# A change to a kernel

A Trainium2 kernel in Tile. Each change is traced through the code before it is run; then its result is given, and at the end why.

## The inputs

From the reference program:

~~~python
D_MODEL = 2048
BATCH = 1
SEQ = 256
DEPTH = 1
GRID_W = 64
CTX_LEN = 256
HEAD_DIM = 128
N_Q_HEADS = 16
N_KV_HEADS = 4
Q_PER_KV = N_Q_HEADS // N_KV_HEADS
WINDOW = 128
BLOCK = 128
ROPE_THETA = 10000.0
GLA_HEADS = 4
GLA_DK = D_MODEL // 2 // GLA_HEADS
GLA_DV = D_MODEL // GLA_HEADS
GLA_LOWRANK = 16
GLA_GATE_NORM = 16.0
GLA_CHUNK = 64
D_FF = 5632
CONV_W = 3
EPS = 1e-6
ATTN_WIDTH = N_Q_HEADS * HEAD_DIM
KV_WIDTH = N_KV_HEADS * HEAD_DIM
GLA_K_WIDTH = GLA_HEADS * GLA_DK
GLA_V_WIDTH = GLA_HEADS * GLA_DV
IN_SPLITS = (ATTN_WIDTH, KV_WIDTH, KV_WIDTH, GLA_K_WIDTH, GLA_K_WIDTH, GLA_V_WIDTH, GLA_V_WIDTH,
             GLA_LOWRANK, GLA_LOWRANK, D_MODEL, D_MODEL)
IN_WIDTH = sum(IN_SPLITS)
kernel_name = "hybrid_swa_gla_convffn_prefix_dit"
_drawn_inputs = setup_inputs
def setup_inputs(seed: int = 0) -> dict:
    key = jax.random.key(seed)
    ks = jax.random.split(key, 24)
    D, L = D_MODEL, DEPTH
    def nrm(k, shape, s):
        return jax.random.normal(k, shape, jnp.float32) * s
    return {
        "x": nrm(ks[0], (BATCH, SEQ, D), 1.0),
        "c": nrm(ks[1], (BATCH, D), 1.0),
        "ctx": nrm(ks[2], (BATCH, CTX_LEN, D), 1.0),
        "c_ctx": nrm(ks[3], (D,), 1.0),
        "w_mod": nrm(ks[4], (L, D, 6 * D), 0.5 * D ** -0.5),
        "b_mod": nrm(ks[5], (L, 6 * D), 0.02),
        "g_mix": 1.0 + nrm(ks[6], (L, D), 0.05),
        "w_in": nrm(ks[7], (L, D, IN_WIDTH), D ** -0.5),
        "q_norm": 1.0 + nrm(ks[8], (L, HEAD_DIM), 0.05),
        "k_norm": 1.0 + nrm(ks[9], (L, HEAD_DIM), 0.05),
        "attn_sink": nrm(ks[10], (L, N_Q_HEADS), 0.5),
        "w_gate_f": nrm(ks[11], (L, GLA_LOWRANK, GLA_K_WIDTH), GLA_LOWRANK ** -0.5),
        "b_gate_f": nrm(ks[12], (L, GLA_K_WIDTH), 0.1),
        "w_gate_b": nrm(ks[13], (L, GLA_LOWRANK, GLA_K_WIDTH), GLA_LOWRANK ** -0.5),
        "b_gate_b": nrm(ks[14], (L, GLA_K_WIDTH), 0.1),
        "gla_norm": 1.0 + nrm(ks[15], (L, GLA_DV), 0.05),
        "w_attn_o": nrm(ks[16], (L, ATTN_WIDTH, D), ATTN_WIDTH ** -0.5),
        "w_gla_o": nrm(ks[17], (L, GLA_V_WIDTH, D), GLA_V_WIDTH ** -0.5),
        "w_out": nrm(ks[18], (L, D, D), D ** -0.5),
        "g_ffn": 1.0 + nrm(ks[19], (L, D), 0.05),
        "w_up": nrm(ks[20], (L, D, 2 * D_FF), D ** -0.5),
        "conv_w": nrm(ks[21], (L, CONV_W, 2 * D_FF), CONV_W ** -0.5),
        "conv_b": nrm(ks[22], (L, 2 * D_FF), 0.02),
        "w_down": nrm(ks[23], (L, D_FF, D), D_FF ** -0.5),
    }
def setup_inputs(seed=0):
    import zlib
    import numpy as np
    out = dict(_drawn_inputs(seed))
    spreads = {}
    factors = {'b_mod': 2.771,
     'g_mix': 4.929,
     'q_norm': 8.0,
     'k_norm': 8.0,
     'attn_sink': 8.0,
     'w_gate_f': 3.885,
     'b_gate_f': 8.0,
     'w_gate_b': 4.315,
     'b_gate_b': 8.0,
     'gla_norm': 8.0,
     'g_ffn': 3.663,
     'conv_b': 8.0}
    for name, (base, spread) in spreads.items():
        noise = np.random.default_rng([zlib.crc32(name.encode()), seed]).standard_normal(out[name].shape)
        drawn = base * np.exp(spread * noise) if base else spread * noise
        out[name] = __import__('jax').numpy.asarray(drawn.astype(out[name].dtype))
    for name, factor in factors.items():
        out[name] = (out[name] * factor).astype(out[name].dtype)
    return out
~~~

## The kernel

This version passes the check below. Parts that the changes do not touch are left out, as marked.

~~~python
from contextlib import ExitStack
import numpy as np
import concourse.bass as bass
import concourse.tile as tile
from concourse import mybir
F32 = mybir.dt.float32
F32R = mybir.dt.float32r
U8 = mybir.dt.uint8
AF = mybir.ActivationFunctionType
ALU = mybir.AluOpType
AX = mybir.AxisListType
PSUM = bass.MemoryType.PSUM
P = 128
D = 2048
T = 256
KT = D // P
HD = 128
GRID_W = 64
EPS = 1e-6
NEG = -3.0e38
ORDERED = (mybir.EngineType.PE, mybir.EngineType.DVE, mybir.EngineType.Activation)
QA, KA, VA, QB, KB, VB, RB = 0, 2048, 2560, 3072, 4096, 5120, 7168
LR, GA, GB = 9216, 9248, 11296
LEAD = 4
NCOL = 128 + 4 * 88 + 16
WARM = (0, 8, 4, 3, 8)
MODB = [(t, 1) for t in range(4)] + [(t, 2) for t in range(4, 16, 2)]
DFF = 5632
SCALE = HD ** -0.5
def layer_kernel(ctx, tc, A, out):
    nc = tc.nc
    V, S, G, PE = nc.vector, nc.scalar, nc.gpsimd, nc.tensor
    pool = lambda *a, **k: ctx.enter_context(tc.tile_pool(*a, **k))
    cst = pool(name="cst", bufs=1)
    big = pool(name="big", bufs=16)
    wr = pool(name="wr", bufs=7)
    wh = pool(name="wh", bufs=3)
    f2 = pool(name="f2", bufs=1)
    sm = pool(name="sm", bufs=4)
    dram = pool(name="dram", bufs=1, space=bass.MemoryType.DRAM)
    acc = pool(name="acc", bufs=4, space=PSUM)
    ps = pool(name="ps", bufs=1, space=PSUM)
    w_in = A["w_in"][0]
    w_mod = A["w_mod"][0]
    F2_BUFS = {"fa": 4, "fb": 4, "fc": 6, "mod": 2}
    def M(name, shape, dt=F32):
        return big.tile(shape, dt, name=name, tag="M")
    def W2(tag, name, shape, dt=F32):
        return f2.tile(shape, dt, name=name, tag=tag, bufs=F2_BUFS[tag])
    def bank(name, shape=(P, 512), side=False):
        return ps.tile(list(shape), F32, name=name, tag="side" if side else "main", bufs=3 if side else 1)
    def split(hi, lo, src):
        S.activation(hi, src, AF.Copy)
        V.tensor_tensor(lo, src, hi.bitcast(F32), op=ALU.subtract)
    last, pin = [None], [None]
    def mm(*a, **k):
        last[0] = PE.matmul(*a, **k).ins
    def after(i):
        if pin[0] is not None:
            tc.add_manual_dep(i.ins, pin[0].name, mybir.DependencyInfo(
                mybir.DependencyClass.NoSync, mybir.DependencyReason.DATA), reason="place among the products")
        return i
    def mm_b(*a, **k):
        return after(PE.matmul(*a, **k))
    def turn_b(*a):
        return after(PE.transpose(*a))
    def here():
        return len(nc.cur_bb.bb.instructions)
    def in_order(start):
        before = {}
        for i in nc.cur_bb.bb.instructions[start:]:
            if i.engine in ORDERED:
                if i.engine in before:
                    tc.add_manual_dep(i, before[i.engine].name, mybir.DependencyInfo(
                        mybir.DependencyClass.NoSync, mybir.DependencyReason.DATA), reason="order of the program")
                before[i.engine] = i
    chain = [None]
    def load(dst, src):
        d = nc.sync.dma_start(dst, src).ins
        if chain and chain[-1] is None:
            chain[:] = [d]
        elif chain:
            tc.add_manual_dep(d, chain[-1].name, mybir.DependencyInfo(
                mybir.DependencyClass.NoSync, mybir.DependencyReason.DATA), reason="order of loads")
            chain[:] = [d]
        return d
    S.preload_act_table_set("natural_log_exp_and_others")
    cT = sm.tile([P, KT, 2], F32, name="cT", tag="t128", bufs=2)
    nc.scalar.dma_start(cT, A["k_cT"])
    sel = cst.tile([P, 34], F32, name="sel")
    nc.scalar.dma_start(sel, A["k_sel"])
    cols = cst.tile([P, NCOL], F32, name="cols")
    nc.scalar.dma_start(cols[:, 0:112], A["k_cols"][:, 0:112])
    ident = cst.tile([P, P], F32, name="ident")
    lmask = cst.tile([P, 7, P], U8, name="lmask")
    sink = cst.tile([P, 16], F32, name="sink")
    ones = cst.tile([P, P], F32, name="ones")
    cS = W2("fb", "cS", [P, KT, 32])
    ccol = cst.tile([P, KT], F32, name="ccol")
    bmod, gmix, gffn = cols[:, 0:96], cols[:, 96:112], cols[:, 112:128]
    cw0, cw1, cw2, cb = (cols[:, 128 + 88 * i:216 + 88 * i] for i in range(4))
    nbg = cols[:, 480:496]
    bsc1 = cst.tile([P, KT], F32, name="bsc1")
    bg_steps = []
    bg_rate = [0.0, 0.0]
    beside = []
    later = []
    count = [0]
    def defer(n, fn):
        later.append([n, fn])
    def flush():
        while later:
            later.pop(0)[1]()
    def tick():
        pin[0] = last[0]
        count[0] += 1
        for e in later:
            e[0] -= 1
        due = [e for e in later if e[0] < 0]
        later[:] = [e for e in later if e[0] >= 0]
        for e in due:
            e[1]()
        if beside:
            beside[2] += beside[1]
            while beside[2] >= 1.0:
                beside[2] -= 1.0
                next(beside[0], None)
        pace()
        pin[0] = None
    def pace():
        bg_rate[1] += bg_rate[0]
        while bg_rate[1] >= 1.0 and bg_steps:
            bg_rate[1] -= 1.0
            bg_steps.pop(0)()
    opening = [True]
    def wload(src):
        n = src.shape[0] // P
        raw = wr.tile([P, 2, 512], F32, name="raw", tag="raw")
        load(raw[:, 0:n, :], src.rearrange("(c p) d -> p c d", p=P))
        return raw
    def wsplit(src, raw=None):
        raw = raw or wload(src)
        with tc.high_priority():
            hi = wh.tile([P, 2, 512], F32R, name="whi", tag="whi")
            lo = wh.tile([P, 2, 512], F32R, name="wlo", tag="wlo")
            n = src.shape[0] // P
            split(hi[:, 0:n, :], lo[:, 0:n, :], raw[:, 0:n, :])
        return hi, lo
    def proj_nat(w, r0, c0, kts, lhs, evac, get=wsplit, spare=0, banks=None):
        go = banks is None
        if go:
            banks = [bank("acx", side=True) if i < spare else acc.tile([P, 512], F32, name="acc", tag="acc")
                     for i in range(len(lhs))]
        for k0 in kts[::2]:
            tick()
            nk = min(2, kts[-1] + 1 - k0)
            hi, lo = get(w[r0 + k0 * P:r0 + (k0 + nk) * P, c0:c0 + 512])
            for i, l in enumerate(lhs):
                for k in range(nk):
                    kt = k0 + k
                    ahi, alo = l(kt)
                    mm(banks[i], ahi, hi[:, k, :], start=(go and kt == kts[0]), stop=False)
                    mm(banks[i], alo, hi[:, k, :], start=False, stop=False)
            if opening[0]:
                pace()
            for i, l in enumerate(lhs):
                for k in range(nk):
                    kt = k0 + k
                    mm(banks[i], l(kt)[0], lo[:, k, :], start=False, stop=(evac is not None and kt == kts[-1]))
        if evac is None:
            return banks
        for i in range(len(lhs)):
            evac(i, banks[i])
    def proj_T(w, c0, kts, rhs, evac, get=wsplit, banks=None, spare=(), nf=4):
        n = len(rhs)
        per = 2 // n
        go = banks is None
        if go:
            banks = [bank("acx", side=True) if i in spare else acc.tile([P, 512], F32, name="acc", tag="acc")
                     for i in range(nf // per)]
        for k0 in kts[::2]:
            tick()
            nk = min(2, kts[-1] + 1 - k0)
            hi, lo = get(w[k0 * P:(k0 + nk) * P, c0:c0 + 512])
            for part in range(2):
                if part and opening[0]:
                    pace()
                for f in range(nf):
                    for k in range(nk):
                        kt = k0 + k
                        w_ = (lo if part else hi)[:, k, f * P:(f + 1) * P]
                        for i, r in enumerate(rhs):
                            b = (f % per) if n == 1 else i
                            o = banks[f // per][:, b * T:(b + 1) * T]
                            ahi, alo = r(kt)
                            mm(o, w_, ahi, start=(go and kt == kts[0] and b == 0 and part == 0),
                                      stop=(evac is not None and kt == kts[-1] and part == 1), skip_group_check=True)
                            if part == 0:
                                mm(o, w_, alo, start=False, stop=False, skip_group_check=True)
        if evac is None:
            return banks
        for i in range(len(banks)):
            evac(i, banks[i])
    def proj_pair(w, c0, kts, pair, banks, evac):
        for k0 in kts[::2]:
            tick()
            nk = min(2, kts[-1] + 1 - k0)
            hi, lo = wsplit(w[k0 * P:(k0 + nk) * P, c0:c0 + 512])
            for f in range(4):
                for k in range(nk):
                    mm(banks[f], hi[:, k, f * P:(f + 1) * P], pair(k0 + k),
                              start=(k0 + k == kts[0]), stop=False, skip_group_check=True)
            for f in range(4):
                for k in range(nk):
                    mm(banks[f][:, 0:T], lo[:, k, f * P:(f + 1) * P], pair(k0 + k)[:, 0, :],
                              start=False, stop=(k0 + k == kts[-1]), skip_group_check=True)
        for f in range(4):
            evac(f, banks[f])
    ALL = list(range(KT))
    def mod_both(b):
# ... lines 221 to 225 left out
        def get(i):
            raw = M("mraw", [P, nk, w])
            load(raw, src[i].rearrange("p (k w) -> p k w", k=nk))
            raws.append(raw)
        def step(i):
            if i == 0:
                a.append(bank(f"pm{b}", (P, w), side=True))
            for k in range(nk):
                kt = i * nk + k
                q = 32 * (kt % 4)
                PE.matmul(a[0][q:q + 32, :], cS[:, kt, :], raws[i][:, k, :], start=(kt < 4), stop=(kt >= 12))
            if i == 16 // nk - 1:
                copy()
        def copy():
            tr.append(W2("fb", "mtr", [P, w]))
            S.activation(tr[0], a[0], AF.Copy)
        def fold():
            pc = bank(f"pcol{b}", (P, 2, n, 2))
            for part in range(2):
                for j in range(n):
                    PE.matmul(pc[:, part, j, :], tr[0][:, (part * n + j) * P:(part * n + j + 1) * P], sel[:, 0:2],
                              start=True, stop=True)
            for part, dst, add in ((0, shift1, bmod), (1, scale1, bsc1)):
                V.tensor_tensor(dst[:, :, t0:t0 + n], pc[:, part].rearrange("p n s -> p s n"),
                                add[:, t0:t0 + n].unsqueeze(1).to_broadcast([P, 2, n]), op=ALU.add)
            d = scale1[:, :, t0:t0 + n]
            V.tensor_tensor(d, d, gmix[:, t0:t0 + n].unsqueeze(1).to_broadcast([P, 2, n]), op=ALU.mult)
        n_ = 16 // nk
        return [lambda i=i: get(i) for i in range(n_)], [lambda i=i: step(i) for i in range(n_)] + [fold]
    def matvec(parts, put=lambda fn: defer(3, fn)):
        seq = [(part, j, k0) for part in parts for j in range(part[4]) for k0 in range(0, KT, 2)]
        raws, a = {}, []
        def get(i):
            if i < len(seq) and i not in raws:
                (w, c0, _, _, _, _), j, k0 = seq[i]
                raws[i] = wload(w[k0 * P:k0 * P + 256, c0 + j * 512:c0 + (j + 1) * 512])
        def step(i):
# ... lines 263 to 275 left out
            if k0 == KT - 2:
                tr = W2("mod", "mtr", [P, 16, 32])
                V.transpose(tr.rearrange("p a c -> p (a c)"), a[0])
                rs = sm.tile([P, 16], F32, name="mrs", tag="mrs", bufs=2)
                V.tensor_reduce(rs, tr, op=ALU.add, axis=AX.X)
                def out():
                    pc = bank("pcl", (32, 16))
                    mm_b(pc, sel[:, 0:32], rs, start=True, stop=True)
                    pv = pc.rearrange("p (a b) -> p b a", b=4)
                    d = dst[:, 4 * j:4 * j + 4]
                    for b4 in range(4):
                        V.tensor_copy(d[32 * b4:32 * b4 + 32, :], pv[:, b4, :])
                    if b0 is not None:
                        V.tensor_tensor(d, d, bmod[:, b0 + j * 4:b0 + j * 4 + 4], op=ALU.add)
                put(out)
        return [lambda i=i: step(i) for i in range(len(seq))]
    def rows_from_cols(name, col):
        pt = bank("pt_" + name, (KT, P), side=True)
        turn_b(pt, col, ident)
        row = sm.tile([KT, P], F32, name="row", tag="t128", bufs=2)
        S.activation(row, pt, AF.Copy)
        d = dram.tile([KT, P], F32, name="d" + name)
        G.dma_start(d, row)
        r = M(name, [P, D])
        G.dma_start(r, d.rearrange("k p -> (k p)").partition_broadcast(P))
        return r
    shift1 = cst.tile([P, 2, KT], F32, name="shift1")
    scale1 = cst.tile([P, 2, KT], F32, name="scale1")
    shift2 = cst.tile([P, KT], F32, name="shift2")
    scale2 = cst.tile([P, KT], F32, name="scale2")
    gcol1 = cst.tile([P, KT], F32, name="gcol1")
    gcol2 = cst.tile([P, KT], F32, name="gcol2")
    s2w = cst.tile([P, 4], F32, name="s2w")
    def rms_scale(ss, n, shape):
        v = sm.tile(shape, F32, name="msq", tag="msq")
        r = sm.tile(shape, F32, name="rstd", tag="rstd")
        t = sm.tile(shape, F32, name="newt", tag="newt")
        V.tensor_scalar(v, ss, 1.0 / n, EPS, op0=ALU.mult, op1=ALU.add)
        S.activation(r, v, AF.Ln)
        S.activation(r, r, AF.Exp, scale=-0.5)
        V.tensor_tensor(t, r, r, op=ALU.mult)
        V.tensor_tensor(t, t, v, op=ALU.mult)
        V.tensor_scalar(t, t, -0.5, 1.5, op0=ALU.mult, op1=ALU.add)
        V.tensor_tensor(r, r, t, op=ALU.mult)
        return r
    def token_rows(tag, name, cols):
        pr = bank("pr", (P, T), side=True)
        for t in range(2):
            dg = sm.tile([P, P], F32, name="dg", tag="t128", bufs=2)
            V.tensor_scalar(dg, ident, cols[:, t:t + 1], None, op0=ALU.mult)
            PE.matmul(pr[:, t * P:(t + 1) * P], ones[:, 0:P], dg, start=True, stop=True)
        r = W2(tag, name, [P, T])
        S.activation(r, pr, AF.Copy)
        return r
    groups = MODB
    xr, rrow1 = [], []
    def load_tokens(s):
        for h in range(2):
            xr.append(M(f"xr{s}{h}", [P, 8, T]))
            for q in (0, 4):
                load(xr[-1][:, q:q + 4, :], A["k_cxT" if s else "k_xT"][h, :, q:q + 4, :])
    def token_sum(s, q, to):
        x_ = xr[2 * s + q // 2][:, 4 * (q % 2):4 * (q % 2) + 4, :]
        sq = wr.tile([P, 4, T], F32, name="sq4", tag="raw")
        S.activation(sq, x_, AF.Square)
        V.tensor_tensor(sq[:, 0:2, :], sq[:, 0:2, :], sq[:, 2:4, :], op=ALU.add)
        for k in range(2):
            PE.matmul(to, ones[:, 0:P], sq[:, k, :], start=(q == 0 and k == 0), stop=(q == 3 and k == 1))
        warm(WARM[0])
    cold = []
    def warm(n):
        if not cold:
            cold.append(acc.tile([P, 512], F32, name="warm", tag="acc"))
        for _ in range(n):
            PE.matmul(cold[0][:, 0:P], ones[:, 0:P], ones[:, 0:P], start=True, stop=True)
    def token_factors(s, ps_):
        vt = W2("fb", "vt", [P, 2, T])
        v, t = vt[:, 0, :], vt[:, 1, :]
        r = W2("fa", f"rrow{s}", [P, T])
        V.tensor_scalar(v, ps_, 1.0 / D, EPS, op0=ALU.mult, op1=ALU.add)
        S.activation(r, v, AF.Ln)
        S.activation(r, r, AF.Exp, scale=-0.5)
        yield
        V.tensor_tensor(t, r, r, op=ALU.mult)
        V.tensor_tensor(t, t, v, op=ALU.mult)
        V.tensor_scalar(t, t, -0.5, 1.5, op0=ALU.mult, op1=ALU.add)
        V.tensor_tensor(r, r, t, op=ALU.mult)
        rrow1.append(r)
    def h_tok(s, t):
        return lambda kt: (hh[s][kt // 8][:, kt % 8, t * P:(t + 1) * P],
                           hl[s][kt // 8][:, kt % 8, t * P:(t + 1) * P])
    def h_all(s):
        return lambda kt: (hh[s][kt // 8][:, kt % 8, :], hl[s][kt // 8][:, kt % 8, :])
    h_x = [h_tok(0, 0), h_tok(0, 1)]
    h_xc = h_x + [h_tok(1, 0), h_tok(1, 1)]
    def affine_split(hi, lo, xk, row, scale, shift):
        V.scalar_tensor_tensor(xk, xk, scale, row, op0=ALU.mult, op1=ALU.mult)
        S.activation(hi, xk, AF.Identity, bias=shift)
        V.scalar_tensor_tensor(lo, xk, shift, hi.bitcast(F32), op0=ALU.add, op1=ALU.subtract)
    def affine_group(ss, t0, n):
        los = []
        for kt in range(t0, t0 + n):
            for s in ss:
                if kt % 8 == 0:
                    hh[s].append(M(f"h{s}{kt // 8}hi", [P, 8, T], F32R))
                    hl[s].append(M(f"h{s}{kt // 8}lo", [P, 8, T], F32R))
                xk = xr[2 * s + kt // 8][:, kt % 8, :]
                hi, lo = hh[s][kt // 8][:, kt % 8, :], hl[s][kt // 8][:, kt % 8, :]
                sh = shift1[:, s, kt:kt + 1]
                V.scalar_tensor_tensor(xk, xk, scale1[:, s, kt:kt + 1], rrow1[s], op0=ALU.mult, op1=ALU.mult)
                S.activation(hi, xk, AF.Identity, bias=sh)
                los.append((lo, xk, sh, hi))
        for lo, xk, sh, hi in los:
            V.scalar_tensor_tensor(lo, xk, sh, hi.bitcast(F32), op0=ALU.add, op1=ALU.subtract)
    def add_to(dst, first):
        def evac(i, b):
            if first:
                if i % 2:
                    V.tensor_copy(dst(i), b)
                else:
                    S.activation(dst(i), b, AF.Copy)
            else:
                V.tensor_tensor(dst(i), dst(i), b, op=ALU.add)
        return evac
    hh, hl = [[], []], [[], []]
    mods = [mod_both(b) for b in range(len(MODB))]
    of_group = [[b for b, (t, _) in enumerate(MODB) if t0 <= t < t0 + n] for t0, n in groups]
    def prep(g):
        out = []
        for b in of_group[g]:
            gets, steps = mods[b]
            t, n = MODB[b]
            for i, f in enumerate(steps):
                out.append([gets[i] if i < len(gets) and b > 2 else None, f])
            out.append([None, lambda t=t, n=n: affine_group((0, 1), t, n)])
        gets = [o[0] for o in out if o[0]]
        lead = gets[:LEAD]
        rest = gets[LEAD:]
        todo = [lambda: [f() for f in lead]]
        for o in out:
            todo.append(lambda o=o, f=(rest.pop(0) if o[0] and rest else None): ((f and f()), o[1]()))
        return todo
    qb0 = [W2("fc", "qb0", [P, 512]) for _ in range(4)]
    kbt = M("kb0", [P, 4, 512])
    vb0 = M("vb0", [P, 4, 512])
    C0 = {"Q": QB, "Q0": QB, "Q1": QB + 512, "K": KB, "V": VB}
    runs, chunks = [], []
    for gi, (t0, n) in enumerate(groups):
        run = ["Q", "K", "V"] if n == 1 else ["Q0", "Q1", "K", "V"]
        runs.append(run[::-1] if gi % 2 else run)
        if n == 1:
            chunks.extend([(t0, 0), (t0, 1)][::-1 if gi % 2 else 1])
        else:
            chunks.extend([w_in[t0 * P:t0 * P + 256, C0[b]:C0[b] + 512] for b in runs[-1]])
    loaded, ready = [], []
    def fetch(n=1):
        for _ in range(n):
            if not chunks:
                return
            src = chunks.pop(0)
            if isinstance(src, tuple):
                kt, p = src
                raw = wr.tile([P, 2, 512], F32, name="raw", tag="raw")
                rows = w_in[kt * P:(kt + 1) * P]
                if p == 0:
                    load(raw.rearrange("p a b -> p (a b)"), rows[:, QB:QB + 1024])
                else:
                    load(raw[:, 0, :], rows[:, KB:KB + 512])
                    load(raw[:, 1, :], rows[:, VB:VB + 512])
                loaded.append(raw)
            else:
                loaded.append(wload(src))
    def halve():
        if loaded:
            raw = loaded.pop(0)
            hi = wh.tile([P, 2, 512], F32R, name="whi", tag="whi")
            lo = wh.tile([P, 2, 512], F32R, name="wlo", tag="wlo")
            split(hi, lo, raw)
            ready.append((hi, lo))
    def take(_=None):
        fetch()
        halve()
        return ready.pop(0)
    def take_one():
        pair = []
        def kv(i):
            def get(_):
                if not pair:
                    pair.append(take())
                return tuple(x[:, i:i + 1, :] for x in pair[0])
            return get
        return {"Q": lambda _: tuple(x.rearrange("p (o a) b -> p o (a b)", o=1) for x in take()),
                "K": kv(0), "V": kv(1)}
    opened = here()
    V.memset(ones, 1.0)
    V.memset(cS, 0.0)
    warm(WARM[1])
    ec = sm.tile([P, KT, 2], F32, name="ec", tag="t128", bufs=2)
    S.activation(ec, cT, AF.Exp, scale=-1.0)
    V.tensor_scalar(ec, ec, 1.0, None, op0=ALU.add)
    V.reciprocal(ec, ec)
    V.tensor_tensor(cS[:, :, 0:2], cT, ec, op=ALU.mult)
    load_tokens(0)
    load_tokens(1)
    for f in mods[0][0]:
        f()
    fetch(1)
    load(ident, A["k_ident"])
    load(cols[:, 112:NCOL], A["k_cols"][:, 112:NCOL])
    fetch(1)
    for f in mods[1][0]:
        f()
    fetch(2)
    load(lmask, A["k_lmask"])
    load(sink, A["attn_sink"][0].partition_broadcast(P))
    for f in mods[2][0]:
        f()
    sums = [bank("pss", (P, T), side=True) for _ in range(2)]
    for q in range(4):
        token_sum(0, q, sums[0])
    token_sum(1, 0, sums[1])
    fx = token_factors(0, sums[0])
    next(fx)
    token_sum(1, 1, sums[1])
    for _ in fx:
        pass
    token_sum(1, 2, sums[1])
    token_sum(1, 3, sums[1])
    for _ in token_factors(1, sums[1]):
        pass
    V.tensor_scalar(bsc1, bmod[:, 16:32], 1.0, None, op0=ALU.add)
    warm(WARM[2])
    for f in mods[0][1][:-1]:
        f()
        warm(WARM[3])
    first = loaded.pop(0)
    hi = wh.tile([P, 2, 512], F32R, name="whi", tag="whi")
    lo = wh.tile([P, 2, 512], F32R, name="wlo", tag="wlo")
    S.activation(hi, first, AF.Copy)
    mods[0][1][-1]()
    warm(WARM[4])
    affine_group((0, 1), 0, 1)
    V.tensor_tensor(lo, first, hi.bitcast(F32), op=ALU.subtract)
    ready.append((hi, lo))
    halve()
    def q_out(i0):
        return lambda i: qb0[i0 + i]
    outs = {"Q": q_out(0), "Q0": q_out(0), "Q1": q_out(2),
            "K": lambda i: kbt[:, i, :], "V": lambda i: vb0[:, i, :]}
    held, done = {}, set()
    for gi, (t0, n) in enumerate(groups):
        kts = ALL[t0:t0 + n]
        run = runs[gi]
        more = gi + 1 < len(groups)
        if gi == 0:
            V.tensor_copy(ccol, cS[:, :, 0])
            bg_steps.extend(mods[1][1] + [lambda: affine_group((0, 1), 1, 1)])
            bg_rate[:] = [1.0, -2.0]
        elif more:
            bg_steps.extend(prep(gi + 1))
            bg_rate[:] = [1.5 * len(bg_steps) / (2 * len(run)) + 0.01, 0.0]
        one = take_one()
        for b in run:
            keep = more and (b == "V" if gi % 2 == 0 else b[0] == "Q")
            banks = held.pop(b, None)
            if b == "Q0" and "Q" in held:
                q4 = held.pop("Q")
                banks, held["Q1"] = q4[0:2], q4[2:4]
            evac = None if keep else add_to(outs[b], b[0] not in done)
            get = one[b] if n == 1 else take
            if b == "V":
                r = proj_nat(w_in, 0, VB, kts, h_xc, evac, get, 2, banks)
            elif b == "K":
                r = proj_T(w_in, KB, kts, [h_all(0), h_all(1)], evac, get, banks)
            elif b == "Q":
                r = proj_T(w_in, QB, kts, [h_all(0)], evac, get, banks, (2, 3), 8)
            else:
                r = proj_T(w_in, C0[b], kts, [h_all(0)], evac, get, banks, (0, 1) if b == "Q1" else ())
            if keep:
                held[b] = r
            elif b != "Q0" or "Q1" not in run[run.index(b):]:
                done.add(b[0])
        while bg_steps:
            bg_steps.pop(0)()
    V.tensor_scalar(nbg, nbg, -1.0, None, op0=ALU.mult)
    in_order(opened)
    opening[0] = False
    chain.clear()
    wtm = M("wtm", [P, 1024])
    for j in range(4):
        G.dma_start(wtm[32 * j:32 * j + 16, :], A["w_gate_f"][0])
        G.dma_start(wtm[32 * j + 16:32 * j + 32, :], A["w_gate_b"][0])
    wgl = M("wgl", [P, 2048], F32R)
    wg = wgl[:, 0:1024]
    lr = wgl[:, 1024:2048].rearrange("p (d t) -> p d t", d=2)
    S.activation(wg, wtm, AF.Copy)
    V.tensor_tensor(wg[64:P, :], wtm[64:P, :], wg[64:P, :].bitcast(F32), op=ALU.subtract)
    wlr = W2("fb", "wlr", [P, KT, 32])
    G.dma_start(wlr, A["k_wlr"])
    pl = bank("plr")
    for k4 in range(4):
        for s in range(2):
            for part in (hh, hl):
                for k in range(4):
                    kt = 4 * k4 + k
                    PE.matmul(pl[32 * k:32 * k + 32, s * T:(s + 1) * T], wlr[:, kt, :],
                              part[s][kt // 8][:, kt % 8, :].bitcast(F32),
                              start=(k4 == 0 and s == 0 and part is hh),
                              stop=(k4 == 3 and part is hl), skip_group_check=True)
    lrp = W2("fb", "lrp", [P, 512])
    S.activation(lrp, pl, AF.Copy)
    pl = bank("plr2")
    for j in range(4):
        PE.matmul(pl[32 * j:32 * j + 32, :], sel[:, 0:32], lrp, start=True, stop=True)
    for d in range(2):
        mk = sel[:, 32 + d:33 + d]
        S.activation(lr[:, d, :], pl, AF.Identity, scale=mk)
        for q in (32, 96):
            r = lr[q:q + 32, d, :]
            V.scalar_tensor_tensor(r, pl[q:q + 32, :], mk[q:q + 32, :], r.bitcast(F32),
                                   op0=ALU.mult, op1=ALU.subtract)
    ssg = sm.tile([P, 4, 2], F32, name="ssg", bufs=1)
    og = []
    def q_evac(half):
        def eq(i, b):
            S.activation(qbt[:, half * 4 + 2 * i:half * 4 + 2 * i + 2, :],
                         b.rearrange("p (f t) -> p f t", f=2), AF.Copy, scale=1.0 / 16)
        return eq
    def gla_A(h, kb, qb, res):
        k_ = kb[:, (h % 2) * 2:(h % 2) * 2 + 2, 0:T]
        kc = kb[:, (h % 2) * 2:(h % 2) * 2 + 2, T:2 * T]
        q_ = qb[:, 2 * h:2 * h + 2, :]
        R = M("segs", [P, 4, 2, T])
        PF, SB, SX, PX = (R[:, i] for i in range(4))
        G.memset(R[:, 2:4], 0.0)
        gc = []
        for d in range(2):
            g_ = W2("fc", "gc", [P, 2, T])
            for dt in range(2):
                f = 2 * h + dt
                pz = bank("pz", side=True)
                mm_b(pz, wg[:, f * P:(f + 1) * P], lr[:, d, :], start=True, stop=True)
                b = nbg[:, d * 8 + f:d * 8 + f + 1]
                e = W2("fb", "ge", [P, 512])
                S.activation(e, pz, AF.Abs, scale=-1.0, bias=b)
                mn = W2("fb", "gm", [P, 512])
                S.activation(mn, pz, AF.Relu, scale=-1.0, bias=b)
                S.activation(e, e, AF.Exp, scale=-1.0)
                S.activation(e, e, AF.Ln, bias=ones[:, 0:1])
                V.tensor_tensor((PF if d == 0 else SB)[:, dt, :], mn[:, 0:T], e[:, 0:T], op=ALU.add)
                G.tensor_tensor(g_[:, dt, :], mn[:, T:2 * T], e[:, T:2 * T], op=ALU.add)
            gc.append(g_)
            yield
        at = sm.tile([P, 2, P], F32, name="at", tag="at", bufs=1)
        pa = bank("pa", (P, 2, P), side=True)
        for t in range(2):
            for dt in range(2):
                mm_b(pa[:, t, :], k_[:, dt, t * P:(t + 1) * P], q_[:, dt, t * P:(t + 1) * P],
                          start=(dt == 0), stop=(dt == 1))
        V.tensor_scalar(at, pa, 2.0, None, op0=ALU.mult)
        def halves(x, m):
            v = x.rearrange("p d (n two h) -> p (d n) two h", two=2, h=m)
            return v[:, :, 0, :], v[:, :, 1, :]
        def products(lv, q2, k2):
            pa = bank("pa", (P, 2, P), side=True)
            for t in range(2):
                tq = t if lv < 7 else 1 - t
                for dt in range(2):
                    mm_b(pa[:, t, :], k2[:, dt, t * P:(t + 1) * P],
                              q2[:, dt, tq * P:(tq + 1) * P], start=(dt == 0), stop=(dt == 1))
            if lv < 7:
                V.copy_predicated(at, lmask[:, lv:lv + 1, :].to_broadcast([P, 2, P]), pa)
            else:
                split(ats[0][:, 0], ats[0][:, 1], at)
                split(ats[1][:, 0], ats[1][:, 1], pa)
# ... lines 651 to 687 left out
        tot = sm.tile([P, 2], F32, name="tot", tag="tot", bufs=2)
# ... lines 689 to 698 left out
        V.tensor_tensor(kf, kf, kc, op=ALU.mult)
        V.tensor_tensor(kg, kg, kc, op=ALU.mult)
# ... lines 701 to 703 left out
        for t in range(2):
            for i, (kk, qq) in enumerate(((kf, q2), (kg, q3))):
                for dt in range(2):
                    mm_b(pa[:, t, :], kk[:, dt, t * P:(t + 1) * P], qq[:, dt, :],
                              start=(i == 0 and dt == 0), stop=(i == 1 and dt == 1))
        atc = [W2("fc", "atc", [P, 2, T], F32R) for _ in range(2)]
        split(atc[0], atc[1], pa)
        res.extend((ats, atc))
    def gla_o(h, a, vh, vl):
        ats, atc = a
# ... lines 714 to 731 left out
    def v_block(c0, name):
        vh, vl = M(name + "h", [P, 4, 512], F32R), M(name + "l", [P, 4, 512], F32R)
        proj_nat(w_in, 0, c0, ALL, h_xc, lambda i, b: split(vh[:, i, :], vl[:, i, :], b))
        return vh, vl
    w_up, w_down = A["w_up"][0], A["w_down"][0]
    sums = []
    def put_sum(fn):
        if up_stage:
            sums.append((count[0], fn))
        else:
            defer(3, fn)
    up_stage = []
    mods = [(w_mod, part * D, ccol, dst, 4, part * 16) for part, dst in
            ((2, gcol1), (3, shift2), (4, scale2), (5, gcol2))]
    bg_steps.extend(matvec(mods[:3], put_sum))
    bg_rate[:] = [0.3, 0.0]
    qbt = M("qb", [P, 8, T])
    for i in range(4):
        q_evac(i // 2)(i % 2, qb0[i])
    def with_gla(h, kb, block):
        res = []
        beside[:] = [gla_A(h, kb, qbt, res), 1.65, 0.0]
        v = block()
        for _ in beside[0]:
            pass
        beside.clear()
        return res, v
    def kb_block():
        kb = M("kb1", [P, 4, 512])
        proj_T(w_in, KB + 512, ALL, [h_all(0), h_all(1)], lambda i, b: S.activation(kb[:, i, :], b, AF.Copy))
        return kb
    a, kb1 = with_gla(0, kbt, kb_block)
    v = M("v0h", [P, 4, 512], F32R), M("v0l", [P, 4, 512], F32R)
    for i in range(4):
        split(v[0][:, i, :], v[1][:, i, :], vb0[:, i, :])
    gla_o(0, a, *v)
    for h in (1, 2, 3):
        a, v = with_gla(h, kb1 if h > 1 else kbt, lambda h=h: v_block(VB + h * 512, f"v{h}"))
        gla_o(h, a, *v)
    att = M("att", [P, 2048])
# ... lines 772 to 786 left out
    def norm_rope(b, r, t, tag):
# ... lines 788 to 791 left out
        s4 = sm.tile([P, 4], F32, name="s4", tag="s4")
        V.tensor_reduce(s4, sq.rearrange("p (h d) -> p h d", h=4), op=ALU.add, axis=AX.X)
        r4 = rms_scale(s4, HD, [P, 4])
        V.tensor_tensor(y, y, r4.unsqueeze(2).to_broadcast([P, 4, P]), op=ALU.mult)
# ... lines 796 to 803 left out
        V.tensor_tensor(z, z, y, op=ALU.add)
        return z
    kTh, kTl = M("kTh", [P, 4, 512], F32R), M("kTl", [P, 4, 512], F32R)
    def ka_evac(i, b):
        z = norm_rope(b, rk if i < 2 else None, i % 2, "fa")
        def turn():
            pt = bank("ptk", (P, 4, P))
            for h in range(4):
                turn_b(pt[:, h, :], z[:, h, :], ident)
            split(kTh[:, :, i * P:(i + 1) * P], kTl[:, :, i * P:(i + 1) * P], pt)
        defer(2 + i, turn)
# ... lines 815 to 818 left out
    def qa_block(g):
        qT = M("qT", [P, 2, 4, T], F32R)
        def evac(t, b):
            z = norm_rope(b, rq, t, "fc")
            def turn():
                pt = bank("ptq", (P, 4, P))
                for h in range(4):
                    turn_b(pt[:, h, :], z[:, h, :], ident)
                split(qT[:, 0, :, t * P:(t + 1) * P], qT[:, 1, :, t * P:(t + 1) * P], pt)
            defer(2 + t, turn)
        proj_nat(w_in, 0, QA + g * 512, ALL, h_x, evac)
        return qT
    def attend(g, qT):
# ... lines 832 to 834 left out
        for t in range(2):
            mx = sm.tile([P, 4], F32, name="mx", tag="mx")
            es = sm.tile([P, 4], F32, name="es", tag="es")
            ds_ = sm.tile([P, 4], F32, name="ds", tag="ds")
# ... lines 839 to 850 left out
            V.scalar_tensor_tensor(mx, mx, SCALE, sk, op0=ALU.mult, op1=ALU.max)
            V.tensor_tensor(es, sk, mx, op=ALU.subtract)
            V.tensor_scalar(mx, mx, -1.0, None, op0=ALU.mult)
            S.activation(es, es, AF.Exp)
# ... lines 855 to 884 left out
    def ga_block():
        proj_nat(w_in, 0, GA, ALL, h_x, lambda t, b: S.activation(m1[0][t], b, AF.Copy))
    for g in range(4):
        beside[:] = [attend(g, qTs), 1.4, -2.9]
        qTs = qa_block(g + 1) if g < 3 else ga_block()
        for _ in beside[0]:
            pass
        beside.clear()
    bg_rate[0] = 0.52
    glan = W2("fb", "glan", [P, 512])
# ... lines 895 to 897 left out
    gl = [M(f"gl{i}", [P, 8, T], F32R) for i in range(2)]
    def to_T(src, hi, lo, j, t):
        pt = bank("pto", (P, 4, P), side=True)
        for k in range(4):
            turn_b(pt[:, k, :], src[:, k * P:(k + 1) * P], ident)
        q4 = slice((j % 2) * 4, (j % 2) * 4 + 4)
        split(hi[j // 2][:, q4, t * P:(t + 1) * P], lo[j // 2][:, q4, t * P:(t + 1) * P], pt)
    for j in range(4):
        def rb_evac(t, b, j=j):
            o_ = og[j // 2][:, j % 2, t, :]
            s_ = W2("fc", "sr", [P, 512])
            S.activation(s_, b, AF.Silu)
            V.scalar_tensor_tensor(o_, o_, rg[:, j, t:t + 1], glan, op0=ALU.mult, op1=ALU.mult)
            V.tensor_tensor(s_, s_, o_, op=ALU.mult)
            defer(3 + t, lambda: to_T(s_, gh, gl, j, t))
        proj_nat(w_in, 0, RB + j * 512, ALL, h_x, rb_evac)
    def tok(hi, lo, t):
        return lambda kt: (hi[kt // 8][:, kt % 8, t * P:(t + 1) * P],
                           lo[kt // 8][:, kt % 8, t * P:(t + 1) * P])
    sig = []
    mh = [M(f"mh{i}", [P, 8, T], F32R) for i in range(2)]
    ml = [M(f"ml{i}", [P, 8, T], F32R) for i in range(2)]
    for j in range(4):
        if j:
            m1.append([W2("fc", "m1", [P, 512]) for _ in range(2)])
            proj_nat(w_in, 0, GA + j * 512, ALL, h_x, lambda t, b: S.activation(m1[-1][t], b, AF.Sigmoid))
        a1 = m1[-1]
        a2 = [W2("fc", "m2", [P, 512]) for _ in range(2)]
        def at_evac(t, b, a1=a1, j=j):
            if j == 0:
                S.activation(a1[t], a1[t], AF.Sigmoid)
            V.tensor_tensor(a1[t], b, a1[t], op=ALU.mult)
        proj_nat(A["w_attn_o"][0], 0, j * 512, ALL, [tok(oh, ol, 0), tok(oh, ol, 1)], at_evac)
        proj_nat(w_in, 0, GB + j * 512, ALL, h_x,
                 lambda t, b, a2=a2: sig.append(S.activation(a2[t], b, AF.Sigmoid)))
        def mg_evac(t, b, j=j, a1=a1, a2=a2):
            V.tensor_tensor(a2[t], b, a2[t], op=ALU.mult)
            V.tensor_tensor(a2[t], a2[t], a1[t], op=ALU.add)
            defer(3 + t, lambda: to_T(a2[t], mh, ml, j, t))
        if j == 3:
            gate1 = []
            defer(3, lambda: gate1.append(rows_from_cols("gate1", gcol1)))
        proj_nat(A["w_gla_o"][0], 0, j * 512, ALL, [tok(gh, gl, 0), tok(gh, gl, 1)], mg_evac)
    with tc.issue_after(sig[-1].ins):
        S.preload_act_table_set("natural_log_exp_and_others")
    assert not bg_steps
    x1 = [M(f"x1_{t}", [P, D]) for t in range(2)]
    for t in range(2):
        nc.sync.dma_start(x1[t], A["x"][0][t * P:(t + 1) * P, :])
    x1T = [M(f"x1T{i}", [P, 8, T]) for i in range(2)]
    ss1 = sm.tile([P, 2, 4], F32, name="ss1", bufs=1)
    defer(4, lambda: V.scalar_tensor_tensor(scale2, scale2, 1.0, gffn, op0=ALU.add, op1=ALU.mult))
    bg_steps.extend(matvec([(w_up, 0, shift2, s2w, 1, None)], put_sum))
    bg_rate[:] = [0.4, 0.0]
    h2u, h2, rrow2 = [], [], []
    for j in range(4):
        def wo_evac(t, b, j=j):
# ... lines 955 to 959 left out
            def turn():
# ... lines 961 to 965 left out
                if t:
                    h2u.append(M(f"h2u{j}", [P, 4, 2, T], F32R))
                    for k in range(4):
                        kt = 4 * j + k
                        xk = x1T[kt // 8][:, kt % 8, :]
                        hi, lo = h2u[j][:, k, 0, :], h2u[j][:, k, 1, :]
                        S.activation(hi, xk, AF.Copy, scale=scale2[:, kt:kt + 1])
                        V.scalar_tensor_tensor(lo, xk, scale2[:, kt:kt + 1], hi.bitcast(F32),
                                               op0=ALU.mult, op1=ALU.subtract)
            defer(1 + t, turn)
        proj_nat(A["w_out"][0], 0, j * 512, ALL, [tok(mh, ml, 0), tok(mh, ml, 1)], wo_evac)
    def second_norm():
        s1 = sm.tile([P, 2], F32, name="s1", bufs=1)
        V.tensor_reduce(s1, ss1, op=ALU.add, axis=AX.X)
        r1 = rms_scale(s1, D, [P, 2])
        def rows():
            pr = bank("pr", (P, T), side=True)
            for t in range(2):
                dg = sm.tile([P, P], F32, name="dg", tag="t128", bufs=2)
# ... lines 985 to 987 left out
            S.activation(rrow2[0], pr, AF.Copy)
            h2.extend(M(f"h2{i}", [P, 4, 2, T], F32R) for i in range(4))
            for kt in range(KT):
                xk = x1T[kt // 8][:, kt % 8, :]
# ... lines 992 to 997 left out
    def up_banks(side):
        if side:
            while sums and count[0] - sums[0][0] >= 4:
                defer(3, sums.pop(0)[1])
        two = [acc.tile([P, 512], F32, name="acc", tag="acc") for _ in range(2)]
        return two + [bank("accs", side=side or f) for f in range(2)]
    for half, blocks in enumerate((range(0, 6), range(6, 11))):
        n = len(blocks)
        ah, al = [], []
        for i, j in enumerate(blocks):
# ... lines 1008 to 1010 left out
            if j == 1:
                bg_steps.extend(matvec(mods[3:], put_sum))
                bg_rate[:] = [0.45, 0.0]
            u = [[W2("fc", "u", [P, 2, T]) for _ in range(2)] for _ in range(2)]
            def up_evac(f, b, side, j=j, u=u, i=i, ah=ah, al=al):
# ... lines 1016 to 1021 left out
                V.tensor_tensor(us, b[:, 0:T], us, op=ALU.add)
                if j == 0 and side == 0:
                    V.tensor_tensor(us, us, rrow2[0], op=ALU.mult)
                    S.activation(us, us, AF.Identity, bias=s2w[:, f:f + 1])
# ... lines 1026 to 1038 left out
            for side in range(2):
                hin = h2u if j == 0 and side == 0 else h2
                proj_pair(w_up, side * DFF + j * 512, ALL, lambda kt, hin=hin: hin[kt // 4][:, kt % 4, :, :],
                          up_banks(side), lambda f, b, side=side: up_evac(f, b, side))
        if half == 0:
            assert not bg_steps
            while sums:
                sums.pop(0)[1]()
            flush()
            gate2 = rows_from_cols("gate2", gcol2)
        for j in range(4):
            def dn_evac(t, b, j=j, half=half, gate2=gate2):
                js = slice(j * 512, (j + 1) * 512)
                y = W2("fc", "yd", [P, 512])
                V.tensor_tensor(y, b, gate2[:, js], op=ALU.mult)
                if half == 0:
                    V.tensor_tensor(x1[t][:, js], x1[t][:, js], y, op=ALU.add)
                else:
                    V.tensor_tensor(y, x1[t][:, js], y, op=ALU.add)
                    nc.sync.dma_start(out[0, t * P:(t + 1) * P, js], y)
# ... lines 1059 to 1084 left out
def _layouts(i):
    f = lambda n: np.asarray(i[n], dtype=np.float32)
    col = lambda v: v.reshape(-1, P).T
    tokens = lambda v: v.T.reshape(2, 8, P, T).transpose(0, 2, 1, 3)
    out = {"k_xT": tokens(f("x")[0]), "k_cxT": tokens(f("ctx")[0]),
           "k_cT": np.stack([col(f("c")[0]), col(f("c_ctx"))], axis=2),
# ... lines 1091 to 1101 left out
_INS = ["x", "w_mod", "w_in", "q_norm", "k_norm", "attn_sink",
        "w_gate_f", "w_gate_b", "gla_norm", "w_attn_o", "w_gla_o", "w_out",
        "w_up", "w_down"]
def kernel(**inputs):
# ... lines 1106 to 1113 left out
    for name, v in data.items():
        a = np.ascontiguousarray(v)
        arrays[f"in_{name}"] = a
        aps[name] = nc.dram_tensor(f"in_{name}", a.shape, mybir.dt.from_np(a.dtype), kind="ExternalInput").ap()
    out = nc.dram_tensor("out_0", (1, T, D), F32, kind="ExternalOutput").ap()
# ... lines 1119 to 1124 left out
~~~

## The check

Each version is built for the chip and then run in the instruction-level simulator with its race detector on. The run must end, and the outputs must be finite and agree with the reference within bounds. A version can fail by a data race, a semaphore race, a deadlock, NaN or inf, wrong values, a read of memory that it has not written, or a refusal by the build. The simulator fills memory that was never written with NaN and refuses most reads of bytes that still belong to an earlier tile. Tile gives a tile its slot at its first write; tiles of one tag take their slots in the order in which the code first writes them, while other ready work may be reordered; a deadlock over slots is found when the kernel is built. The race detector takes semaphore waits and drains, with what follows from them, as order. Queue order serves between TensorE's matmuls and transposes, except in the row-tile case below; on another engine it does not order a compute instruction's write after an earlier compute instruction's read, whatever the distance. It also counts as data races, when nothing orders them, two engines on one PSUM bank and 32-partition quadrant, reads included; two matmuls from different row tiles of one tiling mode into one bank and quadrant; and two Pool instructions in which different Q7 cores both read or both write the same 16 partitions, the cores being counted from each operand's start partition. A wait on an engine's compute instruction covers its earlier compute instructions. Most reads of SBUF or PSUM bytes last written under another tensor's name are refused, padding included.

## Change 1, to the kernel above

~~~diff
--- before.py
+++ after.py
@@ -23,7 +23,7 @@
 LR, GA, GB = 9216, 9248, 11296
 LEAD = 4
 NCOL = 128 + 4 * 88 + 16
-WARM = (0, 8, 4, 3, 8)
+WARM = (1, 8, 6, 4, 8)
 MODB = [(t, 1) for t in range(4)] + [(t, 2) for t in range(4, 16, 2)]
 DFF = 5632
 SCALE = HD ** -0.5
@@ -406,7 +406,7 @@
             gets, steps = mods[b]
             t, n = MODB[b]
             for i, f in enumerate(steps):
-                out.append([gets[i] if i < len(gets) and b > 2 else None, f])
+                out.append([gets[i] if i < len(gets) and b > 4 else None, f])
             out.append([None, lambda t=t, n=n: affine_group((0, 1), t, n)])
         gets = [o[0] for o in out if o[0]]
         lead = gets[:LEAD]
@@ -461,10 +461,10 @@
         def kv(i):
             def get(_):
                 if not pair:
-                    pair.append(take())
+                    pair.append(ready.pop(0))
                 return tuple(x[:, i:i + 1, :] for x in pair[0])
             return get
-        return {"Q": lambda _: tuple(x.rearrange("p (o a) b -> p o (a b)", o=1) for x in take()),
+        return {"Q": lambda _: tuple(x.rearrange("p (o a) b -> p o (a b)", o=1) for x in ready.pop(0)),
                 "K": kv(0), "V": kv(1)}
     opened = here()
     V.memset(ones, 1.0)
@@ -488,8 +488,10 @@
     fetch(2)
     load(lmask, A["k_lmask"])
     load(sink, A["attn_sink"][0].partition_broadcast(P))
-    for f in mods[2][0]:
-        f()
+    for b in (2, 3, 4):
+        for f in mods[b][0]:
+            f()
+        fetch(2)
     sums = [bank("pss", (P, T), side=True) for _ in range(2)]
     for q in range(4):
         token_sum(0, q, sums[0])
@@ -529,7 +531,9 @@
         more = gi + 1 < len(groups)
         if gi == 0:
             V.tensor_copy(ccol, cS[:, :, 0])
-            bg_steps.extend(mods[1][1] + [lambda: affine_group((0, 1), 1, 1)])
+        if n == 1:
+            t, n_ = groups[gi + 1]
+            bg_steps.extend(mods[gi + 1][1] + [halve, lambda t=t, n_=n_: affine_group((0, 1), t, n_), halve])
             bg_rate[:] = [1.0, -2.0]
         elif more:
             bg_steps.extend(prep(gi + 1))
~~~

### Trace

1. The hunks, in order.
   - `WARM` goes from `(0, 8, 4, 3, 8)` to `(1, 8, 6, 4, 8)`. This adds matmuls into the `cold` tile (PSUM pool `acc`).
   - `prep` uses `b > 4` instead of `b > 2`, so it omits the gets for `mods[3]` and `mods[4]`.
   - `take_one` uses `ready.pop(0)` in place of `take()` for Q and for K/V. No fetch and no split happen there any more.
   - The opening replaces the `mods[2]` gets with gets for b = 2, 3, 4, each followed by `fetch(2)`. This touches pool `big` tag "M" and pool `wr` tag "raw".
   - The group loop runs `mods[gi + 1][1] + [halve, affine_group, halve]` in every group with n = 1. This touches pool `wh` and the lists `loaded` and `ready`.

2. `WARM`. `warm` writes `cold[0][:, 0:P]` from `ones`, start and stop both true. `V.memset(ones, 1.0)` and `warm(WARM[1])` come before the first `token_sum`, so `cold` exists and `ones` is written. With `WARM[0] = 1` there are eight more matmuls between the sums. Does one clear the bits of an open sum? The Trainium skill's PSUM page says a first matmul clears bits over its own 2 KiB bank. The sums lie in `side` banks and `cold` in an `acc` bank, and Tile pads each PSUM tile to a bank, so the sums keep their bits. Nothing reads `cold`. Closed.

3. `prep`. `MODB` is (0,1) (1,1) (2,1) (3,1) (4,2) (6,2) up to (14,2), ten entries, and `groups` is the same list. The opening already loads b = 0 to 4. `prep(gi + 1)` now runs only when n = 2, so from gi = 4 with b = 5. The threshold agrees, and no get is doubled or lost.

4. Supply of `ready` by list arithmetic. Before the loop, `first` gives one pair and `halve()` a second, so `ready` holds 2.
   - Group 0 pops 2, for Q and for K/V. Its background steps hold two `halve` calls, and `while bg_steps` drains the rest, so group 1 again starts with 2.
   - Groups 1 and 2 repeat this. The two calls in group 3 prepare Q0 and Q1 of group 4.
   - Loads needed by then: 2 + 4 × 2 = 10. Loads made: 1 + 1 + 2 + 3 × 2 = 10.
   - From group 4 `take` fetches, halves and pops one.

   The chunk order also matches: g0 Q, KV; g1 KV, Q; g2 Q, KV; g3 KV, Q; g4 Q0, Q1. The Python lists never underflow.

5. `wh` with 3 buffers. In group 0 the paces bring the rate to -1, 0, 1, 1, 1, 1, so steps 0, 1, the fold and the first `halve` run at paces 3 to 6. The sixth pace falls inside the V product, when the Q pair's readers have all been issued. Held pairs are KV plus one new. The second `halve` comes in the drain after V. Three slots suffice. Closed.

6. The raw slots. `wr = pool(name="wr", bufs=7)` is unchanged. Which tiles carry tag "raw", in order of first write, in the opening?
   - `fetch(1)`: raw 1.
   - `fetch(1)`: raw 2.
   - `fetch(2)`: raws 3 and 4.
   - the new `fetch(2)` three times: raws 5 to 10. Raws 9 and 10 come from `wload`, same pool and tag.
   - `token_sum`: `sq = wr.tile([P, 4, T], F32, name="sq4", tag="raw")`, eight tiles, entries 11 to 18.

   Before the change there were 4 raws ahead of the first `sq4`, leaving three slots through which the eight `sq4` tiles rotate. Now 10 raws stand ahead of it and there are 7 slots.

7. Can raw 8 get a slot before the first `sq4` is needed? Raws 1 to 7 fill all seven. Raw 8 needs one of them released, and the earliest reader of any raw is `S.activation(hi, first, AF.Copy)`, followed for raw 1 by `V.tensor_tensor(lo, first, hi.bitcast(F32), op=ALU.subtract)`. Raw 2 is read by the later `halve()`; raws 3 to 7 later still.

8. Could those readers run ahead of the sums? `in_order(opened)` links every PE, DVE and Activation instruction to its predecessor on the same engine. `S.activation(sq, x_, AF.Square)` of all eight sums precedes `S.activation(hi, first, AF.Copy)` on Activation. On DVE, the subtract follows `affine_group((0, 1), 0, 1)`, which reads `rrow1[s]`, and that comes from `token_factors` and so from the sums. Raw 1 therefore cannot be released before all eight `sq4` tiles have been written and read.

9. The cycle: the first `sq4` write waits for its place after raws 8, 9 and 10 in tag "raw". Raw 8 waits for the release of raw 1. Raw 1's release waits for the split, which is ordered behind the first `sq4` write. Could `sq4` pass raw 8? Tiles of one tag are first written in code order, so it cannot. Even if it could, no slot is free for it: raws 1 to 7 hold all seven and none is released before the sums.

10. Could some other tile free a slot in "raw"? In the opening only `fetch` and `token_sum` write that tag. `mods` gets use `M("mraw", ...)`, in pool `big`. Nothing else releases a slot, so the cycle holds on every schedule.

11. The "M" tag, briefly. The 16 slots now carry 4 `xr` tiles plus the mod raws of b = 0 to 4 before the four h tiles of group 0. The value of `nk` is in the left-out lines of `mod_both`, so the exact count is left undecided. If each raw held a full [P, 2048] of F32, the count would be 4 + 2 × 4 + 4 = 16. Only the two raws of `mods[0]` would be free when four h tiles are wanted, which would be a second blockage of the same kind. The verdict does not need it.

12. Weighing. The lists, the order of chunks and the warm matmuls are consistent, and no value or unwritten read is at fault on the printed lines. The certain fault is met first: ten "raw" tiles requested ahead of `sq4` with seven buffers, each release lying behind `sq4` through `in_order`. Forecast: the build finds that raw 8 and the `sq4` tiles wait on each other, and reports a deadlock over slots.

Verdict before the run: it deadlocks (chance of passing: 3 in 100).

### Result

The version deadlocked.

~~~text
DeadlockException: Deadlock detected!
Tile raw_174 (needed by I-175, InstDMACopy from kernel.py::79) is waiting for a slot of tag 'raw' (without tag= or offset=, a tile's tag is its name) of pool 'wr' (bufs=7); all of that tag's slots are held by raw_140, raw_144, raw_151, raw_154, raw_162, raw_164, raw_171.
If the tiles on a line above must be live at the same time, raise bufs= for their tag or give some of them another tag.
  line 1123, in kernel: with tile.TileContext(nc) as tc:
~~~

## Trying a fix

Steps 6 to 9 found it: raw_174 is the eighth raw, the seven named holders are raws 1 to 7, and `sq4` queues behind. The sums need another tag. Step 11 likely holds too: 16 "M" tiles precede four h tiles, so the loads of `mods[4]` must come later.

~~~diff
--- before.py
+++ after.py
@@ -337,5 +337,5 @@
     def token_sum(s, q, to):
         x_ = xr[2 * s + q // 2][:, 4 * (q % 2):4 * (q % 2) + 4, :]
-        sq = wr.tile([P, 4, T], F32, name="sq4", tag="raw")
+        sq = wh.tile([P, 4, T], F32, name="sq4", tag="whi")
         S.activation(sq, x_, AF.Square)
         V.tensor_tensor(sq[:, 0:2, :], sq[:, 0:2, :], sq[:, 2:4, :], op=ALU.add)
@@ -489,5 +489,5 @@
     load(lmask, A["k_lmask"])
     load(sink, A["attn_sink"][0].partition_broadcast(P))
-    for b in (2, 3, 4):
+    for b in (2, 3):
         for f in mods[b][0]:
             f()
@@ -532,4 +532,8 @@
         if gi == 0:
             V.tensor_copy(ccol, cS[:, :, 0])
+        if gi == 2:
+            for f in mods[4][0]:
+                f()
+            fetch(2)
         if n == 1:
             t, n_ = groups[gi + 1]
~~~

The eight `sq4` tiles rotate through three idle, equally large "whi" slots, so raw 8 waits only for the first split. With the likely load counts, "M" holds 4 + 6 + 4 = 14 when h is written. At group 2, 12 are live and `mods[4]` fills 16; raws 9 and 10 reuse released slots, in time for group 3. No space is added. The main risk is `nk` or an unseen slot dependency in the left-out lines. Chance of passing: 83 in 100.

The patched version passed the check.

The run confirms that the patch's three hunks together build and pass; the patched version was not run on a chip. The run does not test the new tag of `sq4` apart from the later loads, so step 11's blockage over "M" stays unproven, and its load counts are a guess at left-out lines. The patch cures the slot cycle. It gives up loading `mods[4]` and raws 9 and 10 in the opening. Another tag for the sums is not the only possible mend for "raw": placing the later fetches behind the sums might serve too.

## Why change 1 failed

The deciding rule is that tiles of one tag are first written in code order, each taking its slot at that write. The check's description gives it, so no skill page is needed. Before the change four raws stood ahead of the squares, which left three of the seven slots for `sq4` to rotate through while no raw was released.

On a chip. The build stops while the instructions are being ordered, so no program exists and nothing reaches a chip.

On a chip. The build stops while the instructions are being ordered, so no program exists and nothing reaches a chip.

The trace in hindsight. Steps 6 to 9 decided the case and hold.

Step 5's "steps 0, 1" of `mods[1]` rests on `nk`, which is left out, and does not say so. Step 11 says so for its count of 16 "M" tiles. The message names only 'raw', and the patched version changed what fills both tags at once, so the runs do not settle that second blockage.

To carry over. When loads are moved earlier, count the tiles of their tag in code order up to the first other user of that tag, and check that the release needed by the first tile beyond `bufs` does not lie behind that user through any chain of dependencies, engine order included. Then count every other tag that the same loads fill.
